# A change to a kernel

A Trainium2 kernel in Tile. Each change is traced through the code before it is run; then its result is given, and at the end why.

## The inputs

From the reference program:

~~~python
D_MODEL = 2048
BATCH = 1
SEQ = 512
DEPTH = 1
CTX_LEN = 256
GRID_W = 64
EPS = 1e-6
GLA_HEADS = 4
GLA_DK = 256
GLA_DV = 512
GLA_KEY = GLA_HEADS * GLA_DK
GLA_VAL = GLA_HEADS * GLA_DV
GLA_RANK = 16
GLA_GATE_NORM = 16.0
GLA_CHUNK = 64
RNN_WIDTH = D_MODEL
RNN_BLOCKS = 16
RNN_BLOCK_W = RNN_WIDTH // RNN_BLOCKS
CONV_W = 4
CONV_PAD = (2, 1)
LRU_C = 8.0
IN_SIZES = (GLA_KEY, GLA_KEY, GLA_VAL, GLA_VAL, GLA_RANK, GLA_RANK, RNN_WIDTH, RNN_WIDTH, D_MODEL, D_MODEL)
D_IN = sum(IN_SIZES)
kernel_name = "hybrid_gla_rglru_parallel_prefix_block"
_drawn_inputs = setup_inputs
def setup_inputs(seed: int = 0) -> dict:
    key = jax.random.key(seed)
    ks = jax.random.split(key, 24)
    f32 = jnp.float32
    nrm = lambda k, shape, fan_in: jax.random.normal(k, shape, f32) * fan_in ** -0.5
    x = jax.random.normal(ks[0], (BATCH, SEQ, D_MODEL), f32)
    c = jax.random.normal(ks[1], (BATCH, D_MODEL), f32)
    ctx = jax.random.normal(ks[2], (BATCH, CTX_LEN, D_MODEL), f32)
    c_ctx = jax.random.normal(ks[3], (D_MODEL,), f32)
    w_ada = nrm(ks[4], (DEPTH, D_MODEL, 3 * D_MODEL), D_MODEL) * 0.5
    b_ada = 0.02 * jax.random.normal(ks[5], (DEPTH, 3 * D_MODEL), f32)
    g_norm = 1.0 + 0.05 * jax.random.normal(ks[6], (DEPTH, D_MODEL), f32)
    w_in = nrm(ks[7], (DEPTH, D_MODEL, D_IN), D_MODEL)
    w_gla_a = nrm(ks[8], (DEPTH, 2, GLA_RANK, GLA_KEY), GLA_RANK)
    b_gla_a = 0.5 * jax.random.normal(ks[9], (DEPTH, 2, GLA_KEY), f32)
    g_gla_out = 1.0 + 0.05 * jax.random.normal(ks[10], (DEPTH, GLA_DV), f32)
    w_conv = nrm(ks[11], (DEPTH, CONV_W, RNN_WIDTH), CONV_W)
    b_conv = 0.02 * jax.random.normal(ks[12], (DEPTH, RNN_WIDTH), f32)
    w_rg_a = nrm(ks[13], (DEPTH, 2, RNN_BLOCKS, RNN_BLOCK_W, RNN_BLOCK_W), RNN_BLOCK_W)
    b_rg_a = 0.1 * jax.random.normal(ks[14], (DEPTH, 2, RNN_WIDTH), f32)
    w_rg_x = nrm(ks[15], (DEPTH, 2, RNN_BLOCKS, RNN_BLOCK_W, RNN_BLOCK_W), RNN_BLOCK_W)
    b_rg_x = 0.1 * jax.random.normal(ks[16], (DEPTH, 2, RNN_WIDTH), f32)
    u = jax.random.uniform(ks[17], (DEPTH, 2, RNN_WIDTH), f32, minval=0.9, maxval=0.999)
    a0 = u ** (1.0 / LRU_C)
    lam = jnp.log(a0) - jnp.log1p(-a0)
    w_o_gla = nrm(ks[18], (DEPTH, GLA_VAL, D_MODEL), GLA_VAL)
    w_o_rnn = nrm(ks[19], (DEPTH, RNN_WIDTH, D_MODEL), RNN_WIDTH)
    b_merge = 0.1 * jax.random.normal(ks[20], (DEPTH, 2 * D_MODEL), f32)
    w_out = nrm(ks[21], (DEPTH, D_MODEL, D_MODEL), D_MODEL)
    g_final = 1.0 + 0.05 * jax.random.normal(ks[22], (D_MODEL,), f32)
    return {"x": x, "c": c, "ctx": ctx, "c_ctx": c_ctx, "w_ada": w_ada, "b_ada": b_ada, "g_norm": g_norm,
            "w_in": w_in, "w_gla_a": w_gla_a, "b_gla_a": b_gla_a, "g_gla_out": g_gla_out, "w_conv": w_conv,
            "b_conv": b_conv, "w_rg_a": w_rg_a, "b_rg_a": b_rg_a, "w_rg_x": w_rg_x, "b_rg_x": b_rg_x, "lam": lam,
            "w_o_gla": w_o_gla, "w_o_rnn": w_o_rnn, "b_merge": b_merge, "w_out": w_out, "g_final": g_final}
def setup_inputs(seed=0):
    import zlib
    import numpy as np
    out = dict(_drawn_inputs(seed))
    spreads = {}
    factors = {'g_norm': 2.753,
     'g_gla_out': 8.0,
     'b_rg_a': 8.0,
     'b_rg_x': 6.343,
     'b_merge': 4.399,
     'b_conv': 2.809}
    for name, (base, spread) in spreads.items():
        noise = np.random.default_rng([zlib.crc32(name.encode()), seed]).standard_normal(out[name].shape)
        drawn = base * np.exp(spread * noise) if base else spread * noise
        out[name] = __import__('jax').numpy.asarray(drawn.astype(out[name].dtype))
    for name, factor in factors.items():
        out[name] = (out[name] * factor).astype(out[name].dtype)
    return out
~~~

## The kernel

This version passes the check below. Parts that the changes do not touch are left out, as marked.

~~~python
import concourse.bass as bass
import concourse.tile as tile
from concourse import mybir
from concourse.masks import make_identity
F32 = mybir.dt.float32
F32R = mybir.dt.float32r
AF = mybir.ActivationFunctionType
ALU = mybir.AluOpType
PSUM = bass.MemoryType.PSUM
DRAM = bass.MemoryType.DRAM
P = 128
D = 2048
KT = 16
TX = 512
TC = 256
TA = TX + TC
EPS = 1e-6
WAIT = "wait"
PC_C, PC_CC, PC_SH, PC_SC, PC_GN = 0, 16, 32, 48, 64
PC_BA, PC_GO, PC_WC, PC_BC = 80, 96, 100, 164
PC_BRA, PC_BRX, PC_LAM, PC_BM = 180, 212, 244, 276
NPAR = 308
W_K = 0
W_V = 16
W_R = 48
W_GR = 80
W_Q = 112
W_G = 128
W_M8 = 160
W_M9 = 192
W_OR = 224
W_OG = 256
W_OUT = 288
N_W = 320
START_BLOCKS = [[0], [1], [2], [3]] + [[k, k + 1] for k in range(4, KT, 2)]
VALUES_AT = [(), (("w", 0),), (), (("w", 1),), (), (("n", 4),), (), (("w", 3), ("n", 5))]
class Piece:
    def __init__(self, src, mm=None, post=None, conv=None, pre=None, n=1024):
        self.src, self.mm, self.post, self.conv, self.pre, self.n = src, mm, post, conv, pre, n
        self.hi = self.lo = self.raw = self.raws = self.before = None
class Kern:
    def __init__(self, tc, a, out):
        self.tc, self.nc, self.a, self.out = tc, tc.nc, a, out
        self.side = []
        self.pend = ()
        self.T = {"pe": 0.0, "dve": 0.0, "act": 0.0}
        self.rdy = {}
        self.table = None
        self.lim, self.slack = 4.0, 1.0
        self.conv_done = self.gr_done = self.q_done = self.heads_done = 0
    @staticmethod
    def _n(ap):
        n = 1
        for s in ap.shape[1:]:
            n *= s
        return n
    def _op(self, eng, cost, out, *ins):
        t = max([self.T[eng]] + [self.rdy.get(i.name, 0.0) for i in ins if not isinstance(i, (float, int))])
        self.T[eng] = t + cost
        self.rdy[out.name] = t + cost + 0.1
    TABLE = {AF.Sigmoid: "sig", AF.Exp: "exp", AF.Tanh: "exp", AF.Sqrt: "sqrt", AF.Ln: "ln"}
    def act(self, out, in_, func=AF.Copy, **kw):
        t = self.TABLE.get(func, self.table)
        sw = 1.3 if t != self.table else 0.0
        self.table = t
        self._op("act", self._n(in_) / 1200.0 + 0.2 + sw, out, in_)
        if "accum_out" in kw:
            self.rdy[kw["accum_out"].name] = self.T["act"] + 0.1
        return self.nc.scalar.activation(out=out, in_=in_, func=func, **kw)
    def tt(self, out, in0, in1, op):
        self._op("dve", self._n(out) / 960.0 + 0.08, out, in0, in1)
        return self.nc.vector.tensor_tensor(out=out, in0=in0, in1=in1, op=op)
    def ts(self, out, in0, s1, s2=None, op0=ALU.mult, op1=None):
        self._op("dve", self._n(out) / 960.0 + 0.08, out, in0, s1)
        if op1 is None:
            return self.nc.vector.tensor_scalar(out=out, in0=in0, scalar1=s1, scalar2=None, op0=op0)
        return self.nc.vector.tensor_scalar(out=out, in0=in0, scalar1=s1, scalar2=s2, op0=op0, op1=op1)
    def stt(self, out, in0, s, in1, op0, op1):
        self._op("dve", self._n(out) / 960.0 + 0.08, out, in0, in1)
        return self.nc.vector.scalar_tensor_tensor(out=out, in0=in0, scalar=s, in1=in1, op0=op0, op1=op1)
    def scan(self, out, a, u, init):
        self._op("dve", self._n(out) / 480.0 + 0.08, out, a, u)
        return self.nc.vector.tensor_tensor_scan(
            out=out, data0=a, data1=u, initial=init, op0=ALU.mult, op1=ALU.add
        )
    def side_load(self, out, in_):
        self.rdy[out.name] = self.T["pe"] + 7.0
        self.nc.sync.dma_start(out=out, in_=in_)
    def dep(self, *tiles):
        return tuple(t.name for t in tiles)
    def hilo(self, hi, lo, src):
        self.act(hi, src)
        self.tt(lo, src, hi.bitcast(F32), ALU.subtract)
    def mm(self, out, lhsT, rhs, start, stop, share=1):
        n = self._n(rhs)
        self._op("pe", (n / 2400.0 + 0.003 if n >= 256 else 0.213) / share, out, lhsT, rhs)
        self.nc.tensor.matmul(out, lhsT=lhsT, rhs=rhs, start=start, stop=stop, skip_group_check=True)
    def mm3(self, out, w, x, start, stop):
        (wh, wl), (xh, xl) = w, x
        self.mm(out, wh, xh, start, False)
        self.mm(out, wh, xl, False, False)
        self.mm(out, wl, xh, False, stop)
    def rstd(self, out, ss, n, tmp):
        v, y = tmp[:, 0], tmp[:, 1]
        self.ts(v, ss, 1.0 / n, EPS, ALU.mult, ALU.add)
        self.act(y, v, AF.Sqrt)
        self.nc.vector.reciprocal(out=y, in_=y)
        self.tt(out, y, y, ALU.mult)
        self.tt(out, out, v, ALU.mult)
        self.ts(out, out, -0.5, 1.5, ALU.mult, ALU.add)
        self.tt(out, out, y, ALU.mult)
    def load(self, p):
        if p.pre:
            p.pre()
        raws = p.raws or self.raws
        p.raw = raws[self.nraw % len(raws)].tile([P, 1024], F32, tag="raw", name="raw")
        self.nraw += 1
        self.nc.sync.dma_start(out=p.raw[:, 0:p.n], in_=p.src)
    def do_split(self, p):
        if p.conv:
            p.conv(p.raw)
        else:
            p.hi = self.ring.tile([P, 1024], F32R, tag="whi", name="whi")
            p.lo = self.ring.tile([P, 1024], F32R, tag="wlo", name="wlo")
            self.hilo(p.hi[:, 0:p.n], p.lo[:, 0:p.n], p.raw[:, 0:p.n])
    def run_side(self, force=False):
        T = self.T
        while self.side:
            if not force:
                if max(T["dve"], T["act"]) - T["pe"] > self.lim:
                    return
                if any(self.rdy.get(n, 0.0) + self.slack > T["pe"] for n in self.pend):
                    return
            try:
# ... lines 135 to 145 left out
    def zipg(*gens):
        gens = list(gens)
        while gens:
            for g in list(gens):
                try:
                    yield next(g)
                except StopIteration:
                    gens.remove(g)
    def need(self, done):
        while not done():
            assert self.side
            self.run_side(True)
    def flush_side(self):
        while self.side:
            self.run_side(True)
    def prime(self, pieces):
        self.primed = len(pieces)
        for p in pieces:
            self.load(p)
        return lambda: [self.do_split(p) for p in pieces]
    def run(self, pieces):
        n = len(pieces)
        nl = ns = self.primed
        real = [i for i, p in enumerate(pieces) if p.mm]
        for j, i in enumerate(real):
            target = real[min(j + 2, len(real) - 1)] + 1
            if j + 2 >= len(real):
                target = n
            while ns < target:
                while nl < min(n, ns + 1):
                    self.load(pieces[nl])
                    nl += 1
                self.do_split(pieces[ns])
                ns += 1
            while nl < n and nl - ns < len(pieces[nl].raws or self.raws):
                self.load(pieces[nl])
                nl += 1
            p = pieces[i]
            if p.before:
                p.before()
# ... lines 186 to 190 left out
    def g_feat(self, w0, evac, ctx, pre=None):
        st = {}
        ps = []
        def mk(pi):
            def mm(hi, lo):
                if pi == 0:
                    st["x"] = [self.px.tile([P, 512], F32, tag="px", name="px") for _ in range(2)]
                    if ctx:
                        st["c"] = self.pc.tile([P, 2, 256], F32, tag="pc", name="pc")
                h = hi.rearrange("p (k c) -> p k c", c=256)
                l = lo.rearrange("p (k c) -> p k c", c=256)
                for seg in ((0, 1) if ctx else (0,)):
                    for kk in range(4):
# ... lines 204 to 206 left out
                        for ct in range(2):
# ... lines 208 to 210 left out
                            else:
                                self.mm3(st["c"][:, ct, :], w, (self.chi[:, k, :], self.clo[:, k, :]),
                                         k == 0 and ct == 0, k == KT - 1)
            return mm
        def post():
            for ct in range(2):
                evac(ct, st["x"][ct], st["c"][:, ct, :] if ctx else None)
# ... lines 218 to 220 left out
    def g_tok(self, w0, evac):
        st = {}
        ps = []
        def mk(pi):
            def mm(hi, lo):
                if pi == 0:
                    st["x"] = [self.px.tile([P, 2, 256], F32, tag="px", name="px") for _ in range(2)]
                    st["c"] = self.pc.tile([P, 2, 256], F32, tag="pc", name="pc")
                h = hi.rearrange("p (k c) -> p k c", c=256)
                l = lo.rearrange("p (k c) -> p k c", c=256)
                for seg in range(3):
                    for kk in range(4):
# ... lines 233 to 235 left out
                        for j in range(2):
# ... lines 237 to 240 left out
                            self.mm3(o[:, j, :], (xh[:, k, t0:t0 + P], xl[:, k, t0:t0 + P]),
                                     (h[:, kk, :], l[:, kk, :]), k == 0 and j == 0, k == KT - 1)
            return mm
        for pi in range(4):
            ps.append(Piece(self.a["w"][w0 + pi], mk(pi), (lambda: evac(st["c"], *st["x"])) if pi == 3 else None))
        return ps
    def g_head(self, w0, evac):
        st = {}
        ps = []
        def mk(pi):
            def mm(hi, lo):
                if pi == 0:
                    st["o"] = [self.px.tile([P, 512], F32, tag="px", name="px") for _ in range(4)] + \
                              [self.pc.tile([P, 512], F32, tag="pc", name="pc") for _ in range(2)]
# ... lines 255 to 269 left out
    def build(self):
        tc, nc, a = self.tc, self.nc, self.a
        pools = {}
        def open_pool(name, **kw):
            cm = tc.tile_pool(name=name, **kw)
            pools[name] = cm
            return cm.__enter__()
        def close_pool(name):
            pools.pop(name).__exit__(None, None, None)
# ... lines 279 to 281 left out
        raw = open_pool("raw", bufs=2)
# ... lines 283 to 286 left out
        self.pc = open_pool("pc", bufs=2, space=PSUM)
        self.ps = open_pool("ps", bufs=1, space=PSUM)
        self.kS = dram.tile([8, P, TA], F32, tag="kS", name="kS")
        self.vS = dram.tile([4, P, 6, 512], F32, tag="vS", name="vS")
        self.yS = dram.tile([8, P, 2, 512], F32, tag="yS", name="yS")
        self.oS = dram.tile([8, P, 2, 512], F32, tag="oS", name="oS")
        self.gS = dram.tile([32, P, 512], F32, tag="gS", name="gS")
        self.rS = dram.tile([1, D], F32, tag="rS", name="rS")
        self.par = const.tile([P, NPAR], F32, name="par")
        self.ident = const.tile([P, P], F32, name="ident")
        self.ones = const.tile([P, 1], F32, name="ones")
        self.cp = const.tile([P, 32], F32, name="cp")
# ... lines 299 to 302 left out
        self.xhi = xp.tile([P, KT, TX], F32R, tag="xhi", name="xhi")
        self.xlo = xp.tile([P, KT, TX], F32R, tag="xlo", name="xlo")
        cpool = open_pool("cx", bufs=1)
        self.chi = cpool.tile([P, KT, TC], F32R, tag="chi", name="chi")
        self.clo = cpool.tile([P, KT, TC], F32R, tag="clo", name="clo")
# ... lines 308 to 311 left out
        def to_rnn():
# ... lines 313 to 315 left out
            self.mask = late.tile([P, 384], F32, name="mask")
            self.lax = late.tile([P, TA], F32R, name="lax")
# ... lines 318 to 321 left out
            self.gacc = rp.tile([P, 1024], F32, tag="gacc", name="gacc")
            for n, w, d, m in (("wh", 512, F32R, 1), ("wl", 512, F32R, 1), ("wr", 512, F32, 1), ("gr", TX, F32, 3),
                               ("sgr", TX, F32, 2), ("stg", 512, F32, 2), ("grow", 512, F32, 1), ("xr", TA, F32, 3),
                               ("xh", TA, F32R, 1), ("xc", TA, F32, 1), ("xl", TA, F32R, 1)):
                rp.tile([P, w], d, tag=n, name=n + "0", bufs=m)
# ... lines 327 to 329 left out
        for j in range(8):
            main += self.g_feat(W_R + 4 * j, self.evac_r(j), True)
            main += self.g_feat(W_GR + 4 * j, self.evac_gr(j), False)
            for kind, i in VALUES_AT[j]:
                if kind == "w":
                    main += self.g_head(W_V + 8 * i, self.evac_head(i))
                else:
                    main += self.g_tok(W_V + 4 * i, self.evac_v(i))
        gp = self.gate_pieces()
        mixed = []
        for i, p in enumerate(main):
            mixed.append(p)
            if i >= 20 and i % 2 == 0 and gp:
                mixed.append(gp.pop(0))
        first = pcs + mixed + gp
        def to_gla():
            self.flush_side()
            close_pool("rnn")
            close_pool("cx")
            self.st = open_pool("st", bufs=3)
            self.gl = open_pool("gla", bufs=1)
            self.side.append(self.gla_all())
            self.lim, self.slack = 3.0, 1.5
# ... lines 353 to 363 left out
        R = {}
        def swap():
            self.flush_side()
            close_pool("gla")
            self.yp = yp = open_pool("yp", bufs=1)
            R["y"] = [yp.tile([P, KT, 512], F32R, tag=t, name=t) for t in ("yhi", "ylo")]
            self.m1 = yp.tile([P, KT, 512], F32, tag="m1", name="m1")
        def swap_x():
            R["o"] = [xp.tile([P, KT, 512], F32R, tag=t, name=n) for t, n in (("xhi", "ohi"), ("xlo", "olo"))]
        def swap_m():
            self.mhi, self.mlo = [self.yp.tile([P, KT, 512], F32R, tag=t, name=n)
                                  for t, n in (("yhi", "mhi"), ("ylo", "mlo"))]
        def conv(r, i):
            def f(raw):
                hi, lo = R[r]
                self.hilo(hi[:, 2 * i:2 * i + 2, :].rearrange("p a t -> p (a t)"),
                          lo[:, 2 * i:2 * i + 2, :].rearrange("p a t -> p (a t)"), raw)
            return f
        def flat(t, i):
            return t[i].rearrange("p a t -> p (a t)")
        cy = [Piece(flat(self.yS, i), conv=conv("y", i), pre=swap if i == 0 else None) for i in range(8)]
        co = [Piece(flat(self.oS, i), conv=conv("o", i), pre=swap_x if i == 0 else None) for i in range(8)]
        n = len(main) - 8
        for i in range(8):
            main.insert(n + 2 * i + 1, cy[i])
# ... lines 389 to 407 left out
    def start(self, sp, raw0, raw, prime):
        nc, a, T = self.nc, self.a, self.T
        par = self.par
        INF = 1e9
        SW = 0.18
        LAG = 0.5
        def at(eng, cost, *deps):
            T[eng] = max(T[eng], *deps) + cost if deps else T[eng] + cost
            return T[eng] + 0.08
        dma = [2.0]
        def fetch(out, src, eng=nc.sync, dep=0.0):
            eng.dma_start(out=out, in_=src)
            n = self._n(out)
            dma[0] = max(dma[0], dep) + n * 0.00125
            return dma[0] + 1.9
        sgm = sp.tile([P, 2, 16], F32, name="sgm")
        self.cs = self.sm.tile([P, 2, 16], F32, name="cs", bufs=1)
        S = sp.tile([P, KT, 32], F32, name="S")
# ... lines 426 to 431 left out
        sc1 = sp.tile([P, 16], F32, name="sc1")
# ... lines 433 to 435 left out
        AB = sp.tile([P, KT, 2, 2], F32, name="AB")
        tok = [sp.tile([P, 1024], F32, name=f"tok{i}") for i in range(12)]
        width = TX, TC
        rms = [sp.tile([P, n], F32, name=f"rms{n}") for n in width]
        ones = sp.tile([P, P], F32, name="ones")
# ... lines 441 to 443 left out
        hot = []
        rk = {}
        last = [None]
        def pe(kind, cost, *deps):
            sw = SW if last[0] != kind and "pa" in (kind, last[0]) else 0.0
            last[0] = kind
            return at("pe", cost + sw, *deps)
        def poll():
            n = 0
            while n < len(todo):
                if todo[n][0]() <= T["pe"]:
                    todo.pop(n)[1]()
# ... lines 456 to 458 left out
            while max(T["dve"], T["act"]) <= T["pe"] + LAG:
                ok = [i for i in idle if i[0]() <= T["pe"]]
                if not ok:
                    break
                idle.remove(ok[0])
                ok[0][1]()
            loads()
        tok_ok = [INF] * 2
        px_done = [0] * 8
        sb_free = [0.0]
        pr0 = self.px.tile([P, 4, 2], F32, tag="px", name="pr")
        half = []
        def load_tok(i, d):
            t = fetch(tok[i], a["xT"][i] if i < 8 else a["ctxT"][i - 8], dep=d)
            (idle if i >= 8 else todo).append((lambda: t, lambda: squares(i, t)))
        def squares(i, t):
            if i < 8:
                q = self.ring.tile([P, 1024], F32R, tag="whi", name="sq").bitcast(F32)
                nc.scalar.activation(out=q, in_=tok[i], func=AF.Square)
                e = at("act", 1.06, t)
                if i % 2 == 0:
                    half.append(self.ring.tile([P, 1024], F32R, tag="wlo", name="sh").bitcast(F32)[:, 0:512])
# ... lines 481 to 490 left out
            for j in range(2):
                x = tok[i][:, j * 512:j * 512 + 512]
                if i == 8 and j == 0:
                    nc.scalar.activation(out=acc, in_=x, func=AF.Square)
                    f = at("act", 0.63, t)
# ... lines 496 to 504 left out
        def sums(i, h, r):
            for j in range(4):
                nc.tensor.matmul(pr0[:, j, :], lhsT=h[:, j * P:(j + 1) * P], rhs=ones[:, 0:2],
                                 start=i == 1 and j == 0, stop=i == 7, skip_group_check=True)
            t = pe("pr", 1.87, r)
            if i == 7:
                rstd(0, pr0, t)
        def sums_c(r):
            pr = self.ps.tile([P, 2, 2], F32, tag="sb", name="pr")
            for j in range(2):
                nc.tensor.matmul(pr[:, j, :], lhsT=rms[1][:, j * P:(j + 1) * P], rhs=ones[:, 0:2], start=True, stop=True)
            rstd(1, pr, pe("pr", 0.45, r, sb_free[0]))
        def rstd(s, pr, t):
            n = width[s] // P
            q = sp.tile([P, 4], F32, tag="rq", name="rq")[:, 0:n]
            self.rstd(q, pr[:, :, 0], D, sp.tile([P, 2, 4], F32, tag="rt", name="rt")[:, :, 0:n])
# ... lines 521 to 525 left out
            g = sp.tile([P, 512], F32, tag="hf", name="diag", bufs=2)
# ... lines 527 to 531 left out
        def spread(s, g, r):
            w = width[s]
            pool, tag = (self.ps, "sb") if s else (self.px, "px")
            pr = pool.tile([P, w], F32, tag=tag, name="pr")
            nc.tensor.matmul(pr, lhsT=ones, rhs=g[:, 0:w], start=True, stop=True)
            t = pe("pr", w / 600 + 0.05, r)
            nc.scalar.activation(out=rms[s], in_=pr, func=AF.Copy)
            tok_ok[s] = at("act", w / 1200 + 0.18, t + 0.4)
            if s:
                sb_free[0] = tok_ok[s]
        blocks = START_BLOCKS
        pieces = [(b, i) for b, ks in enumerate(blocks) for i in range(4 * len(ks))]
        slots = [(0.0, raw0.tile([P, 1024], F32, name=f"araw{i}")) for i in range(4)] + [(0.0, t) for t in tok[8:12]]
        araw = {}
        nada, nload = [0], [0]
        order = [("tok", i) for i in range(8)]
        for n in range(len(pieces)):
            order.append(("ada", n))
            if n in (3, 7):
# ... lines 551 to 553 left out
        def loads():
            while nload[0] < len(order):
                kind, n = order[nload[0]]
                if kind == "ada":
                    f = [s for s in slots if n < 24 or all(s[1] is not t for t in tok[8:12])]
                    if not f:
                        return
                    slots.remove(f[0])
                    d, t = f[0]
                    araw[n] = t, fetch(t, a["wss"][n], dep=d)
                elif kind == "tok":
                    d = 0.0
                    if n >= 8:
                        f = [s for s in slots if s[1] is tok[n]]
                        if not f or px_done[0] < 2:
                            return
                        slots.remove(f[0])
# ... lines 571 to 576 left out
        def ada_ready():
            n = nada[0]
            if n >= len(pieces):
                return INF
            b, i = pieces[n]
            w = n + len(blocks[b]) - 1
            if w not in araw:
                return INF
            return max(araw[w][1], pa_free[0] if i == 0 else 0.0)
        def ada():
            b = pieces[nada[0]][0]
            m = len(blocks[b])
            w = 256 * m
            kn = 1024 // w
            for _ in range(m):
                n = nada[0]
                i = pieces[n][1]
                raw_, r = araw.pop(n)
                if i == 0:
                    self.pa = self.ps.tile([P, w], F32, tag="sa", name="pa")
                for kk in range(kn):
                    k = kn * i + kk
                    q = k % 4
                    nc.tensor.matmul(self.pa[32 * q:32 * q + 32], lhsT=S[:, k, :], rhs=raw_[:, kk * w:(kk + 1) * w],
                                     start=k < 4, stop=k >= KT - 4, skip_group_check=True)
                slots.append((pe("pa", 0.45, r, pa_free[0] if i == 0 else 0.0), raw_))
                nada[0] += 1
            if i == 4 * m - 1:
                row = sp.tile([P, 512], F32, tag="hf", name="row", bufs=2)
                nc.scalar.activation(out=row[:, 0:w], in_=self.pa, func=AF.Copy)
                r = pa_free[0] = at("act", w / 1200 + 0.18, T["pe"] + 0.3)
                hot.append((lambda: max(r, sb_free[0]), lambda: mod(b, row, r)))
        def mod(b, row, r):
            m = len(blocks[b])
            pm = self.ps.tile([P, 2 * m, 4, 32], F32, tag="sb", name="pm")
            for j in range(2 * m):
                nc.tensor.transpose(pm[:, j, :, :].rearrange("p q c -> p (q c)"), row[:, j * P:(j + 1) * P], self.ident)
            t = pe("pm", 0.22 * m, r, sb_free[0])
            ms = sp.tile([P, 4, 4, 2], F32, tag="ms", name="ms")
            m4 = sp.tile([P, 4, 2, 2], F32, tag="m4", name="m4")
            m2 = sp.tile([P, 4, 2], F32, tag="m2", name="m2")
# ... lines 618 to 631 left out
        def modulate(k, s, r):
# ... lines 633 to 641 left out
            nc.vector.scalar_tensor_tensor(out=lo[:, k, :], in0=x, scalar=b, in1=hi[:, k, :].bitcast(F32), op0=ALU.add,
                                           op1=ALU.subtract)
            rk[k, s] = t = at("dve", w / 960 + 0.22, t)
            if s == 0:
                px_done[k // 2] += 1
                if px_done[k // 2] == 2 and k > 1:
                    slots.append((t, tok[k // 2]))
        LX = [("x", i) for i in range(6)]
        LC = [("c", i) for i in range(4)]
        fifo = []
        for k in range(KT - 2):
            fifo += [(0, (k,), LX[i:i + 2]) for i in (0, 2, 4)]
        fifo += [(0, (KT - 2, KT - 1), [u]) for u in LX]
        X6, X7 = ("x", 6), ("x", 7)
        for k in range(KT - 2):
            fifo += [(1, (k,), u) for u in (LC[0:2], LC[2:4], [X6, X7])]
        fifo += [(1, (KT - 2, KT - 1), [u]) for u in [X6] + LC + [X7]]
        left = {}
        for c, ks, us in fifo:
            for k in ks:
                left[c, k] = left.get((c, k), 0) + 1
        wk, bank = {}, {}
        kraw = {}
# ... lines 665 to 668 left out
        def load_key(eng):
            n = nkload[0]
            if n < 2 * KT:
                w = cols[n // KT]
                t = raw.tile([P, 1024], F32, tag="raw", name="kraw")
                kraw[n] = t, fetch(t[:, 0:w], a["w"][W_K + n % KT][:, 0:w], eng, kfree[n % 2])
                nkload[0] += 1
                ksplit_soon()
        def ksplit_soon():
            n = nksplit[0]
            if n in kraw and gone[0] >= n - 2:
                r = kraw[n][1]
                todo.append((lambda: r - 0.3, lambda: ksplit(n)))
                nksplit[0] += 1
        def ksplit(n):
            t, r = kraw.pop(n)
            hi = self.ring.tile([P, 1024], F32R, tag="whi", name="khi")
            lo = self.ring.tile([P, 1024], F32R, tag="wlo", name="klo")
# ... lines 687 to 696 left out
        def place(u):
            s, i = u
            if s == "x":
                return ("px", i) if i < 4 else ("pc", i % 2)
            return "px", i
        nst = [0]
        def evac(u):
            s, i = u
            dst = tok[1 + nst[0] // 2][:, nst[0] % 2 * 512:nst[0] % 2 * 512 + 512]
            nst[0] += 1
            nc.scalar.activation(out=dst, in_=bank.pop(u), func=AF.Copy, scale=0.0625)
            bfree[place(u)] = at("act", 0.62)
            if s == "x":
                nc.sync.dma_start(out=self.kS[i][:, TC:TA], in_=dst)
            else:
                for j in range(2):
                    nc.sync.dma_start(out=self.kS[2 * i + j][:, 0:TC], in_=dst[:, j * 256:j * 256 + 256])
        def key_ready():
            if not fifo:
                return INF
            c, ks, us = fifo[0]
            t = 0.0
            for k in ks:
                t = max(t, wk[c, k][2] if (c, k) in wk else INF)
                for s, i in us:
                    t = max(t, rk.get((k, 0 if s == "x" else 1), INF))
            if c and ks[0] == 0:
                t = max([t] + [bfree.get(place(u), INF) for u in us])
            return t
        def key():
            r = key_ready()
            c, ks, us = fifo.pop(0)
            for u in us:
                s, i = u
                if ks[0] == 0:
                    bfree.pop(place(u), None)
                    pool = place(u)[0]
                    bank[u] = (self.px if pool == "px" else self.pc).tile([P, 512], F32, tag=pool, name="k" + s)
                for k in ks:
                    hi, lo, _ = wk[c, k]
                    for e in range(1 if s == "x" else 2):
# ... lines 738 to 742 left out
                        for m, (l, x) in enumerate(((hi, xh), (hi, xl), (lo, xh))):
                            nc.tensor.matmul(o, lhsT=l[:, w], rhs=x[:, k, :], start=k == 0 and m == 0 and e == 0,
                                             stop=k == KT - 1 and m == 2, skip_group_check=True)
                    r = pe("k", 0.69 if s == "x" else 0.71, r)
                if ks[-1] == KT - 1:
# ... lines 748 to 756 left out
        while nada[0] < len(pieces) or hot or fifo:
            poll()
            cand = []
            now = T["pe"]
            if hot:
                cand.append((hot[0][0](), 0))
            kr = key_ready()
            cand.append((kr, 2))
            landed = sum(r <= now for _, r in araw.values())
            if not (fifo and kr <= now and last[0] != "pa" and landed < min(3, len(pieces) - nada[0])):
                cand.append((ada_ready(), 1))
            t0 = max(now, min(c[0] for c in cand))
            pend = [t[0]() for t in todo] + [max(t[0](), T["dve"] - LAG, T["act"] - LAG) for t in idle]
            if t0 > now and pend and min(pend) < t0 and min(pend) > now:
                T["pe"] = min(pend)
                continue
            assert t0 < INF, (now, cand, pend, len(fifo))
            which = min((p for r, p in cand if r <= t0))
            if which == 0:
                hot.pop(0)[1]()
            elif which == 1:
                ada()
            else:
                key()
            if primed is None and nksplit[0] == 2 * KT and not kraw:
                primed = prime()
            if primed and len(fifo) <= 3:
                primed()
                primed = False
        for t in todo + idle:
            t[1]()
    def la_pieces(self):
        st = {}
        ps = []
        for pi in range(2):
            def conv(raw, pi=pi):
                st[pi] = self.ring.tile([P, 1024], F32R, tag="whi", name="wla")
                self.act(st[pi], raw)
                h = st[pi].rearrange("p (k c) -> p k c", c=P)[:, :, 96:P]
                self.tt(h, raw.rearrange("p (k c) -> p k c", c=P)[:, :, 96:P], h.bitcast(F32), ALU.subtract)
            def mm(hi, lo, pi=pi):
                if pi == 0:
                    st["x"] = self.px.tile([P, 512], F32, tag="px", name="px")
                    st["c"] = self.pc.tile([P, 256], F32, tag="pc", name="pc")
                h = st[pi].rearrange("p (k c) -> p k c", c=P)
                for kk in range(8):
                    k = pi * 8 + kk
                    for o, xh, xl in ((st["x"], self.xhi, self.xlo), (st["c"], self.chi, self.clo)):
                        self.mm(o, h[:, kk, :], xh[:, k, :], k == 0, False)
                        self.mm(o[0:96], h[:, kk, 0:96], xl[:, k, :], False, k == KT - 1)
                    yield
            def post():
                for dst, src in ((self.lax[:, 0:TC], st["c"]), (self.lax[:, TC:TA], st["x"])):
                    self.act(dst, src)
                    self.tt(dst[64:96], src[64:96], dst[64:96].bitcast(F32), ALU.subtract)
            ps.append(Piece(self.a["wla"][pi], mm, post if pi == 1 else None, conv=conv))
        return ps
    def evac_v(self, j):
        def f(c, x0, x1):
            h, o = j // 2, (j % 2) * 256
            for i, t in enumerate((c, x0, x1)):
                s = self.rp.tile([P, 512], F32, tag="stg", name="vt", bufs=2).rearrange("p (a c) -> p a c", a=2)
                self.act(s, t)
                self.nc.gpsimd.dma_start(out=self.vS[h, :, 2 * i:2 * i + 2, o:o + 256], in_=s)
        return f
    def evac_head(self, h):
        def f(t, x):
            s = self.rp.tile([P, 512], F32, tag="stg", name="vt", bufs=2)
            self.act(s, x)
            self.nc.gpsimd.dma_start(out=self.vS[h, :, (t + 2) % 6, :], in_=s)
        return f
    def evac_r(self, j):
        def f(ct, x, c):
            self.need(lambda: self.conv_done >= 2 * j + ct - 2)
            xr = self.rp.tile([P, TA], F32, tag="xr", name="xr", bufs=3)
            self.act(xr[:, 0:TC], c)
            self.act(xr[:, TC:TA], x)
            self.xr[2 * j + ct] = xr
        self.xr = getattr(self, "xr", {})
        return f
    def evac_gr(self, j):
        self.gr = getattr(self, "gr", {})
        def f(ct, x, c):
            self.need(lambda: self.gr_done >= 2 * j + ct - 2)
            g = self.rp.tile([P, TX], F32, tag="gr", name="gr", bufs=3)
            self.act(g, x)
            self.gr[2 * j + ct] = g
            self.side.append(self.rnn_block(2 * j + ct))
        return f
    def decay_consts(self):
        lam = self.par[:, PC_LAM:PC_LAM + 32]
        e, z, z2, w = (self.rp.tile([P, 32], F32, name=f"cp{i}") for i in range(4))
# ... lines 849 to 866 left out
    def rnn_block(self, b):
        nc, rp, par = self.nc, self.rp, self.par
        xr, gr = self.xr.pop(b), self.gr.pop(b)
        wr = rp.tile([P, 512], F32, tag="wr", name="wr")
        wh = rp.tile([P, 512], F32R, tag="wh", name="wh")
        wl = rp.tile([P, 512], F32R, tag="wl", name="wl")
        self.side_load(wr, self.a["wrg"][b])
        xc = rp.tile([P, TA], F32, tag="xc", name="xc")
# ... lines 875 to 877 left out
        for j, s in ((0, -2), (1, -1), (3, 1)):
            for lo, hi in ((0, TC), (TC, TA)):
                d0, d1 = max(lo, lo - s), min(hi, hi - s)
                self.stt(xc[:, d0:d1], xr[:, d0 + s:d1 + s], t(j), xc[:, d0:d1], ALU.mult, ALU.add)
            yield 0
        self.conv_done = b + 1
        xh = rp.tile([P, TA], F32R, tag="xh", name="xh")
        xl = rp.tile([P, TA], F32R, tag="xl", name="xl")
# ... lines 886 to 889 left out
        for m in range(4):
            yield self.dep(xl, wl, *g)
            px = self.ps.tile([P, 512], F32, tag="sa", name="rx")
            pcx = self.ps.tile([P, 256], F32, tag="sb", name="rc")
# ... lines 894 to 896 left out
            o = rp.tile([P, TA], F32, tag=f"g{m}", name=f"g{m}")
# ... lines 898 to 903 left out
        sgr = rp.tile([P, TX], F32, tag="sgr", name="sgr", bufs=2)
# ... lines 905 to 909 left out
        for d in range(2):
            r = g[2 * d]
            c = self.cp[:, 16 * d + b:16 * d + b + 1]
            av = rp.tile([P, TA], F32, tag=f"a{d}", name=f"a{d}")
# ... lines 914 to 917 left out
            sq = rp.tile([P, TA], F32, tag="sq", name="sq")
# ... lines 919 to 943 left out
                def conv(raw, hf=hf, k=k):
                    s, acc = self.cs[:, 0, k:k + 1], self.gacc
                    if k == 0:
                        self.ts(acc, raw, s)
                    else:
                        self.stt(acc, raw, s, acc, ALU.mult, ALU.add)
                    if k == KT - 1:
                        self.side.insert(0, self.gate_row(acc, hf))
                out.append(Piece(self.a["wgt"][hf, k], conv=conv))
        return out
    def gate_row(self, acc, hf):
        nc = self.nc
        for j in range(2):
            row = self.rp.tile([P, 512], F32, tag="grow", name="grow")[0:1]
            yield self.dep(acc)
            pr = self.pc.tile([P, 512], F32, tag="pc", name="pr")[0:1]
            nc.tensor.matmul(pr, lhsT=self.ones, rhs=acc[:, j * 512:(j + 1) * 512], start=True, stop=True)
            self.act(row, pr)
            c0 = hf * 1024 + j * 512
            nc.gpsimd.dma_start(out=self.rS[:, c0:c0 + 512], in_=row)
            yield self.dep(row)
    def evac_q(self, h):
        self.qt = getattr(self, "qt", {})
        def f(ct, x, c):
            if ct == 0:
                self.need(lambda: self.q_done >= h)
                self.qn = self.gl.tile([P, 2, TX], F32, tag="q", name="q")
            self.act(self.qn[:, ct, :], x)
            if ct == 1:
                self.qt[h] = self.qn
        return f
    def evac_g(self, h, j):
        self.sg = getattr(self, "sg", {})
        def f(ct, x, c):
            if j == 0 and ct == 0:
                self.need(lambda: self.heads_done >= h)
                self.sg[h] = self.gl.tile([P, 4, TX], F32, tag="sgg", name="sgg")
            e = 2 * j + ct
            s = self.sg[h][:, e, :]
            self.act(s, x, AF.Sigmoid)
            self.stt(s, x, self.par[:, PC_GO + e:PC_GO + e + 1], s, ALU.mult, ALU.mult)
        return f
    def evac_m(self, t):
        def f(ct, x, c):
            s = self.st.tile([P, 512], F32, tag="st", name="mst")
            self.act(s, x, AF.Sigmoid, bias=self.par[:, PC_BM + t + ct:PC_BM + t + ct + 1])
            self.nc.gpsimd.dma_start(out=self.gS[t + ct], in_=s)
        return f
    def gla_all(self):
        self.qt = {}
        yield from self.gla_decay(0)
        for h in range(4):
            while h not in self.qt:
                yield WAIT
            yield from self.gla_scores(h)
            yield from self.gla_out(h)
    def gla_z(self, h):
        nc, gl, par = self.nc, self.gl, self.par
        self.k = gl.tile([P, 2, TA], F32, tag="k", name="k")
        self.side_load(self.k, self.kS[2 * h:2 * h + 2].rearrange("a p t -> p a t"))
        up = self.up
        self.Z = Z = gl.tile([P, 4, TA], F32, tag="Z", name="Z")
        for dd in range(4):
            d, dt = dd // 2, dd % 2
            yield self.dep(up, Z)
            pz = self.ps.tile([P, 512], F32, tag="sa", name="pz")
            pzc = self.ps.tile([P, 256], F32, tag="sb", name="pzc")
# ... lines 1011 to 1016 left out
    def gla_log(self, h):
        gl, Z = self.gl, self.Z
        Zf = Z.rearrange("p a t -> p (a t)")
        T = [gl.tile([P, 1024], F32, tag="s", name="lt", bufs=3) for _ in range(3)]
# ... lines 1021 to 1024 left out
        for i in range(3):
            self.act(T[i], T[i], AF.Ln, bias=1.0)
            z = Zf[:, i * 1024:(i + 1) * 1024]
            self.stt(z, z, 0.0, T[i], ALU.min, ALU.subtract)
            yield 0
        for dd in range(4):
# ... lines 1031 to 1036 left out
    def gla_up(self, h):
        nc, gl = self.nc, self.gl
        upr = gl.tile([P, 512], F32, tag="s", name="upr", bufs=3)
        self.side_load(upr, self.a["wup"][h])
        self.up = gl.tile([P, 512], F32R, tag="up", name="up")
        yield self.dep(upr)
        self.act(self.up, upr)
        self.tt(self.up[32:64], upr[32:64], self.up[32:64].bitcast(F32), ALU.subtract)
        yield 0
    def gla_decay(self, h):
        yield from self.gla_up(h)
        yield from self.gla_z(h)
        yield from self.gla_log(h)
    def gla_scores(self, h):
        nc, gl = self.nc, self.gl
        q, k, Z = self.qt[h], self.k, self.Z
        Ah = gl.tile([P, 6, TX], F32R, tag="Ah", name="Ah")
        Al = gl.tile([P, 6, TX], F32R, tag="Al", name="Al")
        self.A = Ah, Al
        pcs = [self.pc.tile([P, 512], F32, tag="pc", name="pcs") for _ in range(2)]
        s_t = lambda: gl.tile([P, 2, TX], F32, tag="s", name="st", bufs=3)
        h_t = lambda: gl.tile([P, 2, TX], F32R, tag="h", name="ht", bufs=7)
        b4 = lambda t: t.rearrange("p a (c t) -> p a c t", t=P)
        cpv = lambda o, i: nc.vector.tensor_copy(out=o, in_=i)
        S = {}
        def views(d):
            cz = Z[:, 2 * d:2 * d + 2, :]
            return b4(cz), cz[:, :, TC:TA], (P - 1 if d == 0 else 0)
        def make_ctx(d):
            c4, cx, last = views(d)
            Bt = c4[:, :, :, last]
            eB = self.sm.tile([P, 2, 6], F32, tag="eB", name="eB")
            self.act(eB, Bt, AF.Exp, scale=0.0625)
            q1 = s_t()
            self.act(q1, cx, AF.Exp, scale=0.0625)
            pre, fa, fb, bl = (self.sm.tile([P, 2, n], F32, tag=t, name=t)
# ... lines 1073 to 1075 left out
            X = lambda i: eB[:, :, 2 + i:3 + i]
# ... lines 1077 to 1131 left out
        def mm_ctx(d):
            q3h, q3l, kch = S["ctx"]
            for s in range(2):
                for dt in range(2):
                    w = (kch[:, dt, s * P:(s + 1) * P], kch[:, dt, TC + s * P:TC + (s + 1) * P])
                    self.mm3(pcs[s], w, (q3h[:, dt, :], q3l[:, dt, :]), d == 0 and dt == 0, d == 1 and dt == 1)
        def make_k(d):
            c4, cx, last = views(d)
            k1 = s_t()
            self.tt(b4(k1), c4[:, :, 2:6, last:last + 1].to_broadcast([P, 2, 4, P]), b4(cx), ALU.subtract)
            self.act(k1, k1, AF.Exp, scale=0.0625)
            yield 0
            self.tt(k1, k1, k[:, :, TC:TA], ALU.mult)
            k1h, k1l = h_t(), h_t()
            self.act(k1h, k1)
            yield 0
            self.tt(k1l, k1, k1h.bitcast(F32), ALU.subtract)
            S["k"] = k1h, k1l
        def make_qd(d):
            c4, cx, last = views(d)
            G = s_t()
            self.tt(b4(G), b4(cx), b4(cx)[:, :, :, 63:64].to_broadcast([P, 2, 4, P]), ALU.subtract)
# ... lines 1154 to 1167 left out
        def mm_blk(d):
            k1h, k1l = S["k"]
            qah, qal, qb = S["q"]
            pa = self.ps.tile([P, 512], F32, tag="sa", name="pa_")
            pb = self.ps.tile([P, 512], F32, tag="sb", name="pb_")
            ka, kb, kl = (0, 1, 2) if d == 0 else (3, 2, 1)
            kw = lambda dt, j: (k1h[:, dt, j * P:(j + 1) * P], k1l[:, dt, j * P:(j + 1) * P])
            for dt in range(2):
                self.mm3(pa[:, 0:384], kw(dt, ka), (qah[:, dt, 0:384], qal[:, dt, 0:384]), dt == 0, dt == 1)
            for dt in range(2):
                self.mm3(pb[:, 0:256], kw(dt, kb), (qb[:, dt, 0:256], qb[:, dt, 256:512]), dt == 0, dt == 1)
            for dt in range(2):
                self.mm3(pb[:, 256:512], kw(dt, kl), (qah[:, dt, 256:512], qal[:, dt, 256:512]), False, dt == 1)
            if d == 0:
                dst = ((2, 128, 512, pa[:, 0:384]), (3, 256, 512, pb[:, 0:256]), (4, 384, 512, pb[:, 384:512]))
            else:
                dst = ((5, 0, 384, pa[:, 0:384]), (4, 0, 256, pb[:, 0:256]), (3, 0, 128, pb[:, 384:512]))
            for j, t0, t1, src in dst:
                self.hilo(Ah[:, j, t0:t1], Al[:, j, t0:t1], src)
        def make_kd(d):
            G = S["qd"][2]
            kdh, kdl = h_t(), h_t()
            self.hilo(kdh, kdl, G)
            S["kd"] = kdh, kdl
        def mm_diag(d):
            qdh, qdl, _ = S["qd"]
            kdh, kdl = S["kd"]
            pd = [self.ps.tile([P, 2, 256], F32, tag=t, name="pd") for t in ("sa", "sb")]
# ... lines 1196 to 1200 left out
            m = gl.tile([P, 4, P], F32, tag="dg", name="dg") if d == 0 else \
# ... lines 1202 to 1230 left out
        def load_v(i):
            vr.append(s_t())
            self.side_load(vr[i], self.vS[h, :, 2 * i:2 * i + 2, :])
# ... lines 1234 to 1237 left out
        def conv_v(i):
            yield self.dep(vr[i])
            a_, b_ = h_t(), h_t()
            self.hilo(a_, b_, vr[i])
            v.append((a_, b_))
# ... lines 1243 to 1261 left out
    def gla_out(self, h):
# ... lines 1263 to 1266 left out
        po = [self.pc.tile([P, 512], F32, tag="pc", name="po"), self.pc.tile([P, 512], F32, tag="pc", name="po"),
              self.ps.tile([P, 512], F32, tag="sa", name="po"), self.ps.tile([P, 512], F32, tag="sb", name="po")]
        ss = self.sm.tile([P, 4], F32, tag="oss", name="oss")
        rs = self.sm.tile([P, 4], F32, tag="ors", name="ors")
        tmp = self.sm.tile([P, 2, 4], F32, tag="otmp", name="otmp")
# ... lines 1272 to 1281 left out
        on = {}
        def norm(t):
            on[t] = self.st.tile([P, 512], F32, tag="st", name="on")
            self.ts(on[t], po[t], rs[:, t:t + 1])
        norm(0)
        yield 0
        for t in range(4):
# ... lines 1289 to 1292 left out
            pt = (self.pc if t < 2 else self.ps).tile([P, 4, P], F32, tag=("pc", "pc", "sa", "sb")[t], name="pt")
# ... lines 1294 to 1305 left out
    def g_out(self, w0, R, r, evac):
        st = {}
        ps = []
        for pi in range(4):
            def mm(hi, lo, pi=pi):
                if pi == 0:
                    st["x"] = [self.px.tile([P, 512], F32, tag="px", name="px") for _ in range(2)]
# ... lines 1313 to 1322 left out
            def post():
                for ct in range(2):
                    evac(ct, st["x"][ct])
            ps.append(Piece(self.a["w"][w0 + pi], mm, post if pi == 3 else None))
        return ps
    def evac_or(self, j):
        def f(ct, x):
            t = 2 * j + ct
            s = self.st.tile([P, 512], F32, tag="st", name="gst")
            self.nc.gpsimd.dma_start(out=s, in_=self.gS[16 + t])
            self.tt(self.m1[:, t, :], x, s, ALU.mult)
        return f
    def evac_og(self, j):
        def f(ct, x):
            t = 2 * j + ct
            s = self.st.tile([P, 512], F32, tag="st", name="gst")
            self.nc.gpsimd.dma_start(out=s, in_=self.gS[t])
            self.tt(s, x, s, ALU.mult)
            m = self.m1[:, t, :]
            self.tt(m, m, s, ALU.add)
            self.hilo(self.mhi[:, t, :], self.mlo[:, t, :], m)
        return f
    def g_final(self, j):
# ... lines 1346 to 1348 left out
        def setup():
            self.xres = self.xp.tile([P, 4, D], F32, tag="xhi", name="xres")
            gv = self.xp.tile([P, 4, D], F32, tag="xlo", name="gv")
            self.gt, self.gf = gv[:, 0, :], gv[:, 1, :]
            self.junk = gv[:, 2, 0:512]
            gb = gv[:, 3, :]
            self.gb = gb
            self.fss = self.sm.tile([P, 4, 4], F32, tag="fss", name="fss")
        def loads(pi):
            if pi < 4:
                nc.sync.dma_start(out=self.xres[:, pi, :], in_=a["x"][pi * P:(pi + 1) * P, :])
            if pi == 0:
                nc.sync.dma_start(out=self.gt, in_=self.rS.partition_broadcast(P))
            elif pi == 1:
                nc.sync.dma_start(out=self.gb, in_=a["bgt"].partition_broadcast(P))
            elif pi == 4:
                nc.sync.dma_start(out=self.gf, in_=a["gfin"].partition_broadcast(P))
        def mm_k(t, pi, hi, lo):
            for kk in range(2):
                k = 2 * pi + kk
                self.mm3(st["o"][t], (self.mhi[:, k, t * P:(t + 1) * P], self.mlo[:, k, t * P:(t + 1) * P]),
                         (hi[:, kk * 512:(kk + 1) * 512], lo[:, kk * 512:(kk + 1) * 512]), k == 0, k == KT - 1)
        def evac(t, then=None):
            c0 = j * 512
            xr = self.xres[:, t, c0:c0 + 512]
            y = self.st.tile([P, 512], F32, tag="st", name="yt")
            self.tt(y, st["o"][t], self.gt[:, c0:c0 + 512], ALU.mult)
            self.tt(xr, xr, y, ALU.add)
            if then:
                then()
            if j == 3:
                self.act(self.junk, xr, AF.Square, accum_out=self.fss[:, t, j:j + 1])
        def squares():
# ... lines 1382 to 1387 left out
            if j == 2:
                f = self.fss
                self.fsum = self.sm.tile([P, 4], F32, tag="fsum", name="fsum")
# ... lines 1391 to 1393 left out
        held = []
        for pi in range(8):
            def mm(hi, lo, pi=pi):
                if pi == 0:
                    if j == 0:
                        setup()
                    if j % 2 == 1:
                        st["o"] = [self.px.tile([P, 512], F32, tag="px", name="px") for _ in range(4)]
                    else:
                        st["o"] = [self.pc.tile([P, 512], F32, tag="pc", name="px") for _ in range(2)] + \
                                  [self.ps.tile([P, 512], F32, tag=t, name="px") for t in ("sa", "sb")]
# ... lines 1405 to 1422 left out
            def post():
                if j < 3:
                    for t in range(4):
                        evac(t)
                    self.side.append(squares())
            ps.append(Piece(a["w"][W_OUT + 8 * j + pi], mm, post if pi == 7 else None))
        return ps
    def finish(self, t):
        nc = self.nc
        rs = self.sm.tile([P, 1], F32, tag="frs", name="frs")
        v = self.sm.tile([P, 1], F32, tag="fv", name="fv")
        y = self.sm.tile([P, 1], F32, tag="fy", name="fy")
# ... lines 1435 to 1446 left out
            def rest():
                self.ts(x[:, 1280:D], x[:, 1280:D], rs)
                nc.sync.dma_start(out=o[:, 1280:D], in_=x[:, 1280:D])
# ... lines 1450 to 1456 left out
def pack(i):
# ... lines 1458 to 1460 left out
    def g256(w):
        n = w.shape[1] // 256
        return w.reshape(4, 4, P, n, 256).transpose(3, 0, 2, 1, 4).reshape(n * 4, P, 1024)
    def g512(w):
        n = w.shape[1] // 512
        return w.reshape(8, 2, P, n, 512).transpose(3, 0, 2, 1, 4).reshape(n * 8, P, 1024)
# ... lines 1467 to 1480 left out
    la = np.tile(c(6144, 6176), (1, 4))
# ... lines 1482 to 1489 left out
    def col(v):
        return np.asarray(v).reshape(-1, P).T
# ... lines 1492 to 1504 left out
def build(nc, shapes):
    args = {n: nc.dram_tensor(f"in_{n}", s, F32, kind="ExternalInput").ap() for n, s in shapes.items()}
    out = nc.dram_tensor("out_0", (TX, D), F32, kind="ExternalOutput").ap()
    with tile.TileContext(nc) as tc:
        with tc.manual_schedule():
            Kern(tc, args, out).build()
def kernel(**inputs):
    import concourse.bacc as bacc
    from concourse.bass_utils import run_bass_kernel_spmd
    arrays = pack(inputs)
    nc = bacc.Bacc("TRN2", target_bir_lowering=False, num_devices=1)
    build(nc, {n: v.shape for n, v in arrays.items()})
    r = run_bass_kernel_spmd(nc, [{f"in_{n}": v for n, v in arrays.items()}], core_ids=[0])
    return r.results[0]["out_0"].reshape(1, TX, D)
~~~

## The check

Each version is built for the chip and then run in the instruction-level simulator with its race detector on. The run must end, and the outputs must be finite and agree with the reference within bounds. A version can fail by a data race, a semaphore race, a deadlock, NaN or inf, wrong values, a read of memory that it has not written, or a refusal by the build. The simulator fills memory that was never written with NaN and refuses most reads of bytes that still belong to an earlier tile. Tile gives a tile its slot at its first write; tiles of one tag take their slots in the order in which the code first writes them, while other ready work may be reordered; a deadlock over slots is found when the kernel is built.

## Change 1, to the kernel above

~~~diff
--- before.py
+++ after.py
@@ -33,7 +33,7 @@
 W_OUT = 288
 N_W = 320
 START_BLOCKS = [[0], [1], [2], [3]] + [[k, k + 1] for k in range(4, KT, 2)]
-VALUES_AT = [(), (("w", 0),), (), (("w", 1),), (), (("n", 4),), (), (("w", 3), ("n", 5))]
+VALUES_AT = [(), (("w", 0),), (), (), (("w", 1),), (), (("n", 4),), (("w", 3), ("n", 5))]
 class Piece:
     def __init__(self, src, mm=None, post=None, conv=None, pre=None, n=1024):
         self.src, self.mm, self.post, self.conv, self.pre, self.n = src, mm, post, conv, pre, n
@@ -762,8 +762,8 @@
                 cand.append((hot[0][0](), 0))
             kr = key_ready()
             cand.append((kr, 2))
-            landed = sum(r <= now for _, r in araw.values())
-            if not (fifo and kr <= now and last[0] != "pa" and landed < min(3, len(pieces) - nada[0])):
+            if not (fifo and kr <= now and last[0] != "pa" and fifo[0][2][0] != ("x", 0)
+                    and rk.get((fifo[0][1][-1] + 1, 0), INF) <= now):
                 cand.append((ada_ready(), 1))
             t0 = max(now, min(c[0] for c in cand))
             pend = [t[0]() for t in todo] + [max(t[0](), T["dve"] - LAG, T["act"] - LAG) for t in idle]
~~~

### Trace

1. The hunks.
 - `VALUES_AT`: `("w", 1)` moves from j=3 to j=4 and `("n", 4)` from j=5 to j=6. This touches the `main` order, tags `px` and `pc`, and the writes to `vS`.
 - Main loop of `start`: the condition that withholds `ada_ready()` drops `landed` and now reads `fifo[0][2][0]` and `rk`. This touches the PE issue order of `ada` against `key`.

2. Second hunk, names and progress. `fifo[0]` is `(c, ks, us)`, so `[2][0]` is a unit such as `("x", 2)` and `[1][-1]` is the last k. `rk` is keyed `(k, s)`, and `rk.get((k + 1, 0), INF)` matches that.
 - First trip: us = x0,x1, so the comparison with `("x", 0)` is false and ada stays a candidate.
 - k=5, us = x2,x3: ada is withheld only if `rk[6,0] <= now` and `kr <= now`.
 - Last, ks=(14,15): key (16,0) is absent, INF, and ada is allowed.
 Can withholding ada leave no candidate? No: it requires `kr <= now`, and `cand.append((kr, 2))` is unconditional, so `key()` runs. An empty `fifo` short-circuits before the indexing.

3. Does the new ada/key order break slots? `ada` uses ps `sa` and key uses px/pc. The `ada` body still issues whole groups of m pieces, and `mod` still goes through `hot`. The order of `pa` tiles stays `nada` order. `loads`, `key` and `poll` are partly left out; the printed lines show no new sharing.

4. First hunk, contents of `vS`. All five entries remain: w0, w1, n4, n5, w3. `evac_v` with j=4,5 writes head 2, the heads write 0, 1 and 3. Readers come only from `gla_all`, appended in `to_gla`, after `first`. Coverage is intact.

5. The rnn bookkeeping. `evac_r(j)` needs `conv_done >= 2j+ct-2`. The blocks needed were appended by `evac_gr(j-1)` or earlier, whatever values lie between. `assert self.side` is therefore not endangered by the move. The `stg` tiles rotate through two slots and are released by their own DMAs.

6. The pc banks. `self.pc = open_pool("pc", bufs=2, space=PSUM)`. `g_head` at pi == 0 takes four px and `[self.pc.tile(...) for _ in range(2)]`, thus both pc slots, and holds them until its evacuation; eight pieces per head follow from `W_V + 8 * i`. `g_feat` with ctx and `g_tok` take only one pc. Another pc user in this phase is `gate_row`: `pr = self.pc.tile([P, 512], F32, tag="pc", name="pr")[0:1]`. Question: can `gate_row` fall inside a head group?

7. Indices in `main`, taking it as empty before the loop (lines 327 to 329 are left out) and four pieces per `g_feat` and `g_tok`.
 Before:
 - j=0: 0-7; j=1: 8-15, w0 16-23; j=2: 24-31
 - j=3: 32-39, w1 40-47; j=4: 48-55
 - j=5: 56-63, n4 64-67; j=6: 68-75
 - j=7: 76-83, w3 84-91, n5 92-95
 After:
 - j=3: 32-39; j=4: 40-47, w1 48-55
 - j=5: 56-63; j=6: 64-71, n4 72-75
 - j=7 unchanged
 Gate pieces go in after i = 20, 22, ...: number m follows i = 20+2m. With 16 per half, the k=15 piece of hf 0 (m=15) follows i=50, and that of hf 1 (m=31) follows i=82.

8. When does the row start? `run` splits ahead to `real[j + 2] + 1`, so the piece behind 50 is converted while i=49 is being served. Its conv does `self.side.insert(0, self.gate_row(acc, hf))`, at the head of the side queue. Before, i=49 lay in the R group of j=4, with one pc held and one free. After, i=49 is the second piece of w1, with both pc tiles partly accumulated. For hf 1, i=81 lies in the GR group (80-83, no pc held) in both versions.

9. Could the row's matmul be delayed past i=55? `gate_row` yields `dep(acc)` and then issues its matmul. `run_side` holds back while DVE/ACT lead PE by more than 4.0 or a name in `self.pend`, such as `acc`, is not ready plus slack. By the model, a head piece has two k times six token blocks times three 512-column products, 36 × 0.216, near 7.8 µs. Some six pieces remain, over 45 µs, so the row is resumed within w1. The yields inside the head's mm and the calls to `run_side` are in left-out lines, but side work is placed between matmuls throughout this phase.

10. Consequence. PE then has, in program order under `tc.manual_schedule()`: w1 matmuls, the row matmul, further w1 matmuls. The row's first write needs a pc slot. Both belong to w1's tiles, released only after `evac_head` reads them, which follows w1's later matmuls behind the row on the same PE queue. Matmuls start and complete in program order, by the Trainium skill's TensorE page. That closes a cycle, and the first-write order within tag `pc` offers no other slot.

11. Weighing. The `start` change closes as a pure reordering, and the values coverage closes. The slot cycle on `pc` is met while the kernel is being built, before any numeric result. The remaining doubt is in the unprinted start of `main` and the exact side-queue calls. The forecast is a deadlock over the pc slots between `gate_row(acc, 0)` and the head group of w1.

Verdict before the run: it deadlocks (chance of passing: 10 in 100).

### Result

The version deadlocked.

~~~text
DeadlockException: Deadlock detected!
Tile pr_4839 (needed by I-4840, InstMatmult from kernel.py::960) is waiting for a slot of tag 'pc' of pool 'pc' (bufs=2); all of that tag's slots are held by pc_4742, pc_4743.
Tile raw_4863 (needed by I-4864, InstDMACopy from kernel.py::118) is waiting for a slot of tag 'raw' (without tag= or offset=, a tile's tag is its name) of pool 'raw' (bufs=2); all of that tag's slots are held by raw_4801, raw_4803.
If the tiles on a line above must be live at the same time, raise bufs= for their tag or give some of them another tag.
  line 1516, in kernel: build(nc, {n: v.shape for n, v in arrays.items()})
  line 1508, in build: with tile.TileContext(nc) as tc:
~~~

## Trying a fix

Steps 6 to 10 found it: `pr_4839`, needed by matmul I-4840 of `gate_row`, waits while w1's `pc_4742` and `pc_4743` hold both `pc` slots. `raw_4863` is the message's second waiter, likely downstream. Repair: the first row must precede w1, with its matmuls traced before `gacc` is reused.

~~~diff
--- before.py
+++ after.py
@@ -48,5 +48,5 @@
         self.table = None
         self.lim, self.slack = 4.0, 1.0
-        self.conv_done = self.gr_done = self.q_done = self.heads_done = 0
+        self.conv_done = self.gr_done = self.q_done = self.heads_done = self.rows = 0
     @staticmethod
     def _n(ap):
@@ -340,5 +340,5 @@
         for i, p in enumerate(main):
             mixed.append(p)
-            if i >= 20 and i % 2 == 0 and gp:
+            if i >= 12 and i % 2 == 0 and gp:
                 mixed.append(gp.pop(0))
         first = pcs + mixed + gp
@@ -945,4 +945,5 @@
                     s, acc = self.cs[:, 0, k:k + 1], self.gacc
                     if k == 0:
+                        self.need(lambda: self.rows >= 2 * hf)
                         self.ts(acc, raw, s)
                     else:
@@ -960,4 +961,5 @@
             nc.tensor.matmul(pr, lhsT=self.ones, rhs=acc[:, j * 512:(j + 1) * 512], start=True, stop=True)
             self.act(row, pr)
+            self.rows += 1
             c0 = hf * 1024 + j * 512
             nc.gpsimd.dma_start(out=self.rS[:, c0:c0 + 512], in_=row)
~~~

The k=15 pieces now follow main indices 42 and 74, so the rows start near 41, in the R group of j=4, and 73, in n4. Either group leaves one `pc` slot free. The `need` completes the first row before `gacc` is overwritten and before w1 at 48. The second has some ten pieces before w3 at 84. Remaining risks are the left-out start of `main`, the side queue's stepping and the earlier gate loads. They weigh less than the removed cycle. Chance of passing: 80 in 100.

The patched version passed the check.

The run confirms that the patched order builds and passes, though no chip ran it; placement and `need` were not tested apart. The patch cures the fault and keeps the change. It gives up the later gate start. "the first row must precede w1" is too strong: by the inferred indices the R group at 56 holds one `pc`, so a row after w1 would fit. The second row before w3 still rests on placement, with no `need` on `rows`.

## Why change 1 failed

Under `tc.manual_schedule()`, a group that keeps every slot of a tag until its last matmul leaves no room for another tile of that tag whose matmul is traced between its matmuls. The rule comes from the slot count and from the program order that `tc.manual_schedule()` keeps on the PE queue. Before the change, by the inferred indices, the first row fell in the R group of j=4, which leaves one slot free; nothing in the printed code enforced that.

On a chip. The build stops while the instructions are being ordered, so no program exists and nothing reaches a chip.

The trace in hindsight. Steps 6 to 8 decided it, and step 10 closed the cycle. Step 7 rested on the unprinted start of `main` and step 9 on unprinted `run_side` lines. The message settles the doubt of step 9, for a row was resumed while both slots were held. The indices of step 7 and the order of `gate_pieces` remain inferred, and the message names neither the half nor the head. The changed condition in `start` stands in the patched version, so it is not the fault.

To carry over. When a change moves groups in a piece list that is interleaved with another by index, recompute where the last interleaved piece of each series is converted, and compare the PSUM slots held by the group then open with the slots its follow-up work needs.
